# Scheduling of the queued norm and transpose steps inside the output-projection phases of the trunk's second half

A Trainium2 kernel in Tile, reviewed for correctness before it was run.

## The reference

~~~python
import jax, jax.numpy as jnp
from jax import lax
import numpy as np
D_MODEL = 1024
BATCH = 1
SEQ = 1024
DEPTH = 2
RNN_WIDTH = 1024
RNN_BLOCKS = 16
RNN_CONV = 4
LRU_C = 8.0
NSA_HEADS = 16
NSA_KV_HEADS = 4
HEAD_DIM = 64
GQA_REP = NSA_HEADS // NSA_KV_HEADS
CMP_BLOCK = 32
CMP_STRIDE = 16
CMP_HIDDEN = 128
SLC_BLOCK = 64
SLC_TOPK = 4
WINDOW = 256
Q_CHUNK = 64
FORCE_BONUS = 1.0e4
ROPE_THETA = 500000.0
ROPE_DIM = HEAD_DIM // 4
SC_WIDTH = D_MODEL
SC_CONV = 3
D_FF = 2816
FFN_CONV = 3
EPS = 1e-6
NEG = -1e30
AB_SPLITS = (RNN_WIDTH, RNN_WIDTH, NSA_HEADS * HEAD_DIM) + (NSA_KV_HEADS * HEAD_DIM,) * 6 + (3 * NSA_HEADS,)
AB_IN = sum(AB_SPLITS)
AB_MIX = RNN_WIDTH + NSA_HEADS * HEAD_DIM
kernel_name = 'hybrid_rglru_nsa_shortconv_trunk'
def rms_norm(x, g):
    xf = x.astype(jnp.float32)
    y = xf * lax.rsqrt(jnp.mean(xf * xf, axis=-1, keepdims=True) + EPS)
    return (y * g.astype(jnp.float32)).astype(x.dtype)
def causal_dwconv(x, w, b):
    K, C = w.shape
    y = lax.conv_general_dilated(x, w[:, None, :].astype(x.dtype), window_strides=(1,),
                                 padding=[(K - 1, 0)], dimension_numbers=('NWC', 'WIO', 'NWC'),
                                 feature_group_count=C)
    return y + b.astype(x.dtype)
def rope_partial(x, pos):
    half = ROPE_DIM // 2
    inv = jnp.power(jnp.float32(ROPE_THETA), -jnp.arange(half, dtype=jnp.float32) / half)
    ang = pos.astype(jnp.float32)[:, None] * inv[None, :]
    cos = jnp.cos(ang)[None, :, None, :]
    sin = jnp.sin(ang)[None, :, None, :]
    x1 = x[..., :half].astype(jnp.float32)
    x2 = x[..., half:ROPE_DIM].astype(jnp.float32)
    rot = jnp.concatenate([x1 * cos - x2 * sin, x2 * cos + x1 * sin], axis=-1).astype(x.dtype)
    return jnp.concatenate([rot, x[..., ROPE_DIM:]], axis=-1)
def rg_lru(x, w_r, b_r, w_i, b_i, lam):
    Bsz, T, W = x.shape
    xb = x.reshape(Bsz, T, RNN_BLOCKS, W // RNN_BLOCKS)
    r = jax.nn.sigmoid(jnp.einsum('btnc,ncd->btnd', xb, w_r).reshape(Bsz, T, W) + b_r)
    i = jax.nn.sigmoid(jnp.einsum('btnc,ncd->btnd', xb, w_i).reshape(Bsz, T, W) + b_i)
    log_a = -LRU_C * r.astype(jnp.float32) * jax.nn.softplus(-lam.astype(jnp.float32))
    a = jnp.exp(log_a)
    u = jnp.sqrt(-jnp.expm1(2.0 * log_a)) * (i * x).astype(jnp.float32)
    def combine(left, right):
        a1, b1 = left
        a2, b2 = right
        return a1 * a2, a2 * b1 + b2
    _, h = lax.associative_scan(combine, (a, u), axis=1)
    return h.astype(x.dtype)
def compress(t, pe, w1, w2):
    Bsz, T, G, hd = t.shape
    n_cmp = (T - CMP_BLOCK) // CMP_STRIDE + 1
    idx = np.arange(n_cmp)[:, None] * CMP_STRIDE + np.arange(CMP_BLOCK)[None, :]
    blk = t[:, idx] + pe[:, None, :].astype(t.dtype)
    blk = blk.transpose(0, 1, 3, 2, 4).reshape(Bsz, n_cmp, G, CMP_BLOCK * hd)
    return jax.nn.gelu(blk @ w1) @ w2, idx[:, -1]
def nsa(q, kc, vc, ks, vs, kw, vw, gate_logits, pe_k, pe_v, wk1, wk2, wv1, wv2):
    Bsz, T = q.shape[:2]
    G, R, hd = NSA_KV_HEADS, GQA_REP, HEAD_DIM
    scale = HEAD_DIM ** -0.5
    pos = jnp.arange(T)
    q_rot = rope_partial(q, pos)
    ks = rope_partial(ks, pos)
    kw = rope_partial(kw, pos)
    k_cmp, cmp_end = compress(kc, pe_k, wk1, wk2)
    v_cmp, _ = compress(vc, pe_v, wv1, wv2)
    n_cmp = k_cmp.shape[1]
    cmp_end = jnp.asarray(cmp_end)
    n_slc = T // SLC_BLOCK
    k_sel = min(SLC_TOPK, n_slc)
    cs = np.arange(n_cmp) * CMP_STRIDE
    js = np.arange(n_slc) * SLC_BLOCK
    overlap = jnp.asarray(((cs[:, None] < js[None, :] + SLC_BLOCK) &
                           (cs[:, None] + CMP_BLOCK > js[None, :])).astype(np.float32))
    ksb = ks.reshape(Bsz, n_slc, SLC_BLOCK, G, hd).transpose(0, 3, 1, 2, 4)
    vsb = vs.reshape(Bsz, n_slc, SLC_BLOCK, G, hd).transpose(0, 3, 1, 2, 4)
    kwp = jnp.pad(kw, ((0, 0), (WINDOW, 0), (0, 0), (0, 0)))
    vwp = jnp.pad(vw, ((0, 0), (WINDOW, 0), (0, 0), (0, 0)))
    bi = jnp.arange(Bsz)[:, None, None, None]
    gi = jnp.arange(G)[None, :, None, None]
    blk_ids = jnp.arange(n_slc)
    f32 = jnp.float32
    def chunk(args):
        qn, qr, gt, s = args
        t = s + jnp.arange(Q_CHUNK)
        qn5 = qn.reshape(Bsz, Q_CHUNK, G, R, hd)
        qr5 = qr.reshape(Bsz, Q_CHUNK, G, R, hd)
        sc = jnp.einsum('bqgrd,bngd->bgrqn', qn5, k_cmp, preferred_element_type=f32) * scale
        mask_c = cmp_end[None, :] <= t[:, None]
        p_c = jnp.where(mask_c, jax.nn.softmax(jnp.where(mask_c, sc, NEG), axis=-1), 0.0)
        o_c = jnp.einsum('bgrqn,bngd->bqgrd', p_c.astype(v_cmp.dtype), v_cmp, preferred_element_type=f32)
        imp = jnp.einsum('bgrqn,nj->bgqj', p_c, overlap)
        forced = (blk_ids[None, :] == 0) | (blk_ids[None, :] == (t // SLC_BLOCK)[:, None])
        imp = jnp.where(forced, imp + FORCE_BONUS, imp)
        imp = jnp.where(blk_ids[None, :] * SLC_BLOCK <= t[:, None], imp, NEG)
        _, sel = lax.top_k(imp, k_sel)
        kg = ksb[bi, gi, sel]
        vg = vsb[bi, gi, sel]
        ss = jnp.einsum('bqgrd,bgqkld->bgrqkl', qr5, kg, preferred_element_type=f32) * scale
        tok = sel[..., None] * SLC_BLOCK + jnp.arange(SLC_BLOCK)
        mask_s = (tok <= t[None, None, :, None, None])[:, :, None]
        ss = jnp.where(mask_s, ss, NEG)
        p_s = jax.nn.softmax(ss.reshape(ss.shape[:4] + (k_sel * SLC_BLOCK,)), axis=-1).reshape(ss.shape)
        o_s = jnp.einsum('bgrqkl,bgqkld->bqgrd', p_s.astype(vg.dtype), vg, preferred_element_type=f32)
        kwin = lax.dynamic_slice_in_dim(kwp, s, WINDOW + Q_CHUNK, axis=1)
        vwin = lax.dynamic_slice_in_dim(vwp, s, WINDOW + Q_CHUNK, axis=1)
        j = s - WINDOW + jnp.arange(WINDOW + Q_CHUNK)
        mask_w = (j[None, :] <= t[:, None]) & (j[None, :] > t[:, None] - WINDOW) & (j[None, :] >= 0)
        sw = jnp.einsum('bqgrd,bjgd->bgrqj', qr5, kwin, preferred_element_type=f32) * scale
        p_w = jax.nn.softmax(jnp.where(mask_w, sw, NEG), axis=-1)
        o_w = jnp.einsum('bgrqj,bjgd->bqgrd', p_w.astype(vwin.dtype), vwin, preferred_element_type=f32)
        g = jax.nn.sigmoid(gt.astype(f32)).reshape(Bsz, Q_CHUNK, G, R, 3)
        o = g[..., 0:1] * o_c + g[..., 1:2] * o_s + g[..., 2:3] * o_w
        return o.reshape(Bsz, Q_CHUNK, NSA_HEADS * hd).astype(q.dtype)
    n_chunk = T // Q_CHUNK
    to_chunks = lambda a: a.reshape((Bsz, n_chunk, Q_CHUNK) + a.shape[2:]).swapaxes(0, 1)
    starts = jnp.arange(n_chunk) * Q_CHUNK
    out = lax.map(chunk, (to_chunks(q), to_chunks(q_rot), to_chunks(gate_logits), starts))
    return out.swapaxes(0, 1).reshape(Bsz, T, NSA_HEADS * hd)
def mixer_ab(h, w_in, conv_w, conv_b, w_r, b_r, w_i, b_i, lam, pe_k, pe_v, wk1, wk2, wv1, wv2, w_out):
    Bsz, T, _ = h.shape
    splits = np.cumsum(AB_SPLITS)[:-1].tolist()
    xr, gr, q, kc, vc, ks, vs, kw, vw, gl = jnp.split(h @ w_in, splits, axis=-1)
    y_rnn = rg_lru(causal_dwconv(xr, conv_w, conv_b), w_r, b_r, w_i, b_i, lam) * jax.nn.gelu(gr)
    kv = lambda a: a.reshape(Bsz, T, NSA_KV_HEADS, HEAD_DIM)
    y_att = nsa(q.reshape(Bsz, T, NSA_HEADS, HEAD_DIM), kv(kc), kv(vc), kv(ks), kv(vs), kv(kw), kv(vw),
                gl.reshape(Bsz, T, NSA_HEADS, 3), pe_k, pe_v, wk1, wk2, wv1, wv2)
    return jnp.concatenate([y_rnn, y_att], axis=-1) @ w_out
def mixer_c(h, w_in, conv_w, conv_b, w_out):
    bg, cg, v = jnp.split(h @ w_in, 3, axis=-1)
    return (bg * causal_dwconv(cg * v, conv_w, conv_b)) @ w_out
def conv_ffn(h, w_gate, w_up, conv_w, conv_b, w_down):
    g = causal_dwconv(h @ w_gate, conv_w, conv_b)
    return (jax.nn.silu(g) * (h @ w_up)) @ w_down
def setup_inputs(seed: int = 0) -> dict:
    key = jax.random.key(seed)
    keys = iter(jax.random.split(key, 48))
    NE = (DEPTH + 1) // 2
    NO = DEPTH // 2
    f32 = jnp.float32
    def w(shape, fan_in, scale=1.0):
        return jax.random.normal(next(keys), shape, f32) * (scale * fan_in ** -0.5)
    def small(shape):
        return 0.02 * jax.random.normal(next(keys), shape, f32)
    def gain(shape):
        return 1.0 + small(shape)
    x = jax.random.normal(next(keys), (BATCH, SEQ, D_MODEL), f32)
    c = jax.random.normal(next(keys), (BATCH, D_MODEL), f32)
    a_target = jax.random.uniform(next(keys), (NE, RNN_WIDTH), f32, 0.9, 0.999)
    s = a_target ** (1.0 / LRU_C)
    lam = jnp.log(s) - jnp.log1p(-s)
    bw = RNN_WIDTH // RNN_BLOCKS
    return {
        'x': x,
        'c': c,
        'mod_w': w((DEPTH, D_MODEL, 6 * D_MODEL), D_MODEL, 0.5),
        'mod_b': small((DEPTH, 6 * D_MODEL)),
        'norm_mix_pre': gain((DEPTH, D_MODEL)),
        'norm_mix_post': gain((DEPTH, D_MODEL)),
        'norm_ffn_pre': gain((DEPTH, D_MODEL)),
        'norm_ffn_post': gain((DEPTH, D_MODEL)),
        'ab_w_in': w((NE, D_MODEL, AB_IN), D_MODEL),
        'ab_conv_w': w((NE, RNN_CONV, RNN_WIDTH), RNN_CONV),
        'ab_conv_b': small((NE, RNN_WIDTH)),
        'lru_w_r': w((NE, RNN_BLOCKS, bw, bw), bw),
        'lru_b_r': small((NE, RNN_WIDTH)),
        'lru_w_i': w((NE, RNN_BLOCKS, bw, bw), bw),
        'lru_b_i': small((NE, RNN_WIDTH)),
        'lru_lam': lam,
        'cmp_pe_k': small((NE, CMP_BLOCK, HEAD_DIM)),
        'cmp_pe_v': small((NE, CMP_BLOCK, HEAD_DIM)),
        'cmp_wk1': w((NE, CMP_BLOCK * HEAD_DIM, CMP_HIDDEN), CMP_BLOCK * HEAD_DIM),
        'cmp_wk2': w((NE, CMP_HIDDEN, HEAD_DIM), CMP_HIDDEN),
        'cmp_wv1': w((NE, CMP_BLOCK * HEAD_DIM, CMP_HIDDEN), CMP_BLOCK * HEAD_DIM),
        'cmp_wv2': w((NE, CMP_HIDDEN, HEAD_DIM), CMP_HIDDEN),
        'ab_w_out': w((NE, AB_MIX, D_MODEL), AB_MIX),
        'sc_w_in': w((NO, D_MODEL, 3 * SC_WIDTH), D_MODEL),
        'sc_conv_w': w((NO, SC_CONV, SC_WIDTH), SC_CONV),
        'sc_conv_b': small((NO, SC_WIDTH)),
        'sc_w_out': w((NO, SC_WIDTH, D_MODEL), SC_WIDTH),
        'ffn_w_gate': w((DEPTH, D_MODEL, D_FF), D_MODEL),
        'ffn_w_up': w((DEPTH, D_MODEL, D_FF), D_MODEL),
        'ffn_conv_w': w((DEPTH, FFN_CONV, D_FF), FFN_CONV),
        'ffn_conv_b': small((DEPTH, D_FF)),
        'ffn_w_down': w((DEPTH, D_FF, D_MODEL), D_FF),
    }
def reference(x, c, mod_w, mod_b, norm_mix_pre, norm_mix_post, norm_ffn_pre, norm_ffn_post,
              ab_w_in, ab_conv_w, ab_conv_b, lru_w_r, lru_b_r, lru_w_i, lru_b_i, lru_lam,
              cmp_pe_k, cmp_pe_v, cmp_wk1, cmp_wk2, cmp_wv1, cmp_wv2, ab_w_out,
              sc_w_in, sc_conv_w, sc_conv_b, sc_w_out,
              ffn_w_gate, ffn_w_up, ffn_conv_w, ffn_conv_b, ffn_w_down):
    c_act = jax.nn.silu(c)
    for i in range(DEPTH):
        mod = c_act @ mod_w[i] + mod_b[i]
        sh_m, sc_m, g_m, sh_f, sc_f, g_f = jnp.split(mod[:, None, :], 6, axis=-1)
        h = rms_norm(x, norm_mix_pre[i]) * (1.0 + sc_m) + sh_m
        if i % 2 == 0:
            e = i // 2
            y = mixer_ab(h, ab_w_in[e], ab_conv_w[e], ab_conv_b[e], lru_w_r[e], lru_b_r[e],
                         lru_w_i[e], lru_b_i[e], lru_lam[e], cmp_pe_k[e], cmp_pe_v[e],
                         cmp_wk1[e], cmp_wk2[e], cmp_wv1[e], cmp_wv2[e], ab_w_out[e])
        else:
            o = i // 2
            y = mixer_c(h, sc_w_in[o], sc_conv_w[o], sc_conv_b[o], sc_w_out[o])
        x = x + (1.0 + g_m) * rms_norm(y, norm_mix_post[i])
        h = rms_norm(x, norm_ffn_pre[i]) * (1.0 + sc_f) + sh_f
        y = conv_ffn(h, ffn_w_gate[i], ffn_w_up[i], ffn_conv_w[i], ffn_conv_b[i], ffn_w_down[i])
        x = x + (1.0 + g_f) * rms_norm(y, norm_ffn_post[i])
    return x
_drawn_inputs = setup_inputs
def setup_inputs(seed=0):
    import zlib
    import numpy as np
    out = dict(_drawn_inputs(seed))
    spreads = {}
    factors = {'norm_ffn_post': 3.247,
     'lru_b_r': 8.0,
     'lru_b_i': 7.04,
     'cmp_pe_k': 26.403,
     'cmp_pe_v': 8.0,
     'sc_conv_b': 6.196,
     'ffn_conv_b': 3.384}
    for name, (base, spread) in spreads.items():
        noise = np.random.default_rng([zlib.crc32(name.encode()), seed]).standard_normal(out[name].shape)
        drawn = base * np.exp(spread * noise) if base else spread * noise
        out[name] = __import__('jax').numpy.asarray(drawn.astype(out[name].dtype))
    for name, factor in factors.items():
        out[name] = (out[name] * factor).astype(out[name].dtype)
    return out
~~~

## The kernel before

This version deadlocked:

~~~text
DeadlockException: Deadlock detected!
Tile x_19107 (needed by I-19108, InstDMACopy from kernel.py::242) is waiting for a slot of tag 'y4' of pool 'y' (bufs=1); all of that tag's slots are held by x_19045.
Tile y_18913 (needed by I-18914, InstTensorCopy from kernel.py::1312) is waiting for a slot of tag 'y0' of pool 'y' (bufs=1); all of that tag's slots are held by y_18508.
Tile y_18917 (needed by I-18918, InstTensorCopy from kernel.py::1312) is waiting for a slot of tag 'y2' of pool 'y' (bufs=1); all of that tag's slots are held by y_18512.
Tile x_19138 (needed by I-19139, InstDMACopy from kernel.py::242) is waiting for a slot of tag 'y5' of pool 'y' (bufs=1); all of that tag's slots are held by x_19076.
Tile mm_18941 (needed by I-18942, InstMatmult from kernel.py::1128) is waiting for a slot of tag 'mm' (without tag= or offset=, a tile's tag is its name) of pool 'psF' (bufs=4); all of that tag's slots are held by mm_18670, mm_18671, mm_18921, mm_18922.
Tile w_st_19166 (needed by I-19167, InstDMACopy from kernel.py::138) is waiting for a slot of tag 'w_st' (without tag= or offset=, a tile's tag is its name) of pool 'w' (bufs=3); all of that tag's slots are held by w_st_18802, w_st_18865, w_st_18927.
If the tiles on a line above must be live at the same time, raise bufs= for their tag or give some of them another tag.
  line 1470, in kernel: with _tile.TileContext(nc, schedule_with_timeline_sim=True) as tc:
~~~

Parts that the change does not touch are left out, as marked.

~~~python
import math
from contextlib import ExitStack
import itertools
import numpy as np
import concourse.bass as bass
import concourse.tile as tile
from concourse import mybir
from concourse._compat import with_exitstack
FT = mybir.dt.float32
FR = mybir.dt.float32r
BF = mybir.dt.bfloat16
AF = mybir.ActivationFunctionType
OP = mybir.AluOpType
AX = mybir.AxisListType
PSUM = bass.MemoryType.PSUM
DRAM = bass.MemoryType.DRAM
T = 1024
D = 1024
NT = 8
NH = 16
NG = 4
HD = 64
FF = 2816
NF = FF // 128
NCMP = 64
NBLK = 16
NEG = -1e30
LRU_C = 8.0
EPS = 1e-6
# ... lines 30 to 42 left out
COL, NCOL = _col_layout()
N_SMALL, N_MID = COL["wk2"][0], COL["win"][0]
def _unit_order():
# ... lines 46 to 59 left out
    for n, u in enumerate(ab):
        order.append(u)
        if u[0] == "ab" and later and n > 0:
            order.append(later.pop(0))
    order.extend(later)
    for g in range(4):
# ... lines 66 to 69 left out
    def ffn(i, mods):
        for f in range(NF):
            order.extend([("fg", i, f), ("fu", i, f)])
            for _ in range(2 if f % 8 == 7 else 1):
                if mods and f > 0:
                    order.append(mods.pop(0))
        out(("fd", i), NF)
    ffn(0, mod(0, 5) + mod(1, 1, 0))
    mods = mod(1, 2, 4, 3)
    for c in range(4):
        for us in ((8 + 2 * c, 16 + 2 * c), (9 + 2 * c, 17 + 2 * c), (2 * c, 2 * c + 1)):
            order.extend(("sc", u) for u in us)
            if c + us[0] > 8:
                order.extend(mods.pop(0) for _ in range(2))
    order.extend(mods)
    out(("sco",), 8)
    ffn(1, mod(1, 5))
    return order
UNITS = _unit_order()
UNIT_AT = {u: i for i, u in enumerate(dict.fromkeys(UNITS))}
GATES = ("ab", 36)
N_FIRST = 19
# ... lines 92 to 95 left out
class K:
# ... lines 97 to 101 left out
    def pool(self, name, bufs=1, **kw):
        return self.tc.tile_pool(name=name, bufs=bufs, reuse_waits="tile", **kw)
# ... lines 104 to 119 left out
    def w_first(self, i):
        return i < N_FIRST and i % (self.n0 + self.ns) < self.n0
    def w_room(self):
        i = self.w_dma_n
# ... lines 124 to 126 left out
    def w_pump(self, ahead):
        upto = min(len(UNITS), self.w_next + ahead)
        while True:
            moved = False
            while self.w_dma_n < len(UNITS) and self.w_room():
                i = self.w_dma_n
                if self.w_first(i):
                    st = self.p_w0.tile([128, 1024], FT, name="w_st0", bufs=self.n0)
                else:
                    st = self.p_w.tile([128, 1024], FT, name="w_st", bufs=self.ns)
# ... lines 137 to 141 left out
            while self.w_split_n < upto and self.w_split_n < self.w_dma_n:
# ... lines 143 to 147 left out
                prev = [k for k in range(i) if not _is_raw(UNITS[k])]
                if len(prev) >= self.nw and prev[-self.nw] not in self.w_used:
                    break
                hi = self.p_wx.tile([128, 1024], FR, name="w_hi", bufs=self.nw)
                lo = self.p_wx.tile([128, 1024], FR, name="w_lo", bufs=self.nw)
                st = self.w_st.pop(i)
                if UNITS[i] == GATES:
                    h3, s3 = (x.rearrange("p (k n) -> p k n", n=128) for x in (hi, st))
# ... lines 156 to 181 left out
    def w_free(self, i, pump=0):
        if _is_raw(UNITS[i]):
            self.w_done.add(i)
            self.w_st.pop(i)
        else:
            self.w_hl.pop(i)
        self.w_used.add(i)
        if pump:
# ... lines 190 to 209 left out
    def mods_here(self, limit=99):
        n = 0
        while n < limit and self.w_next < len(UNITS) and _is_mod(UNITS[self.w_next]):
            self.mod_unit(*UNITS[self.w_next][1:])
            n += 1
            if n % 8 == 5 and self.mod_due:
                self.mod_due.pop()()
        if self.mod_due:
            self.mod_due.pop()()
    def mod_col(self, gain, i, v):
        c = self.p_sm.tile([128, 8], FT, name="rowc", bufs=2)
# ... lines 221 to 230 left out
    def rstd(self, x, junk):
        nc = self.nc
        v = self.p_sm.tile([128, 1], FT, name="rs_v", bufs=8)
        nc.scalar.activation(junk, x, AF.Square, accum_out=v)
        nc.vector.tensor_scalar(v, v, 1.0 / D, EPS, op0=OP.mult, op1=OP.add)
        r = self.p_sm.tile([128, 1], FT, name="rs_r", bufs=8)
# ... lines 237 to 268 left out
    def y_tile(self, n, name="y"):
        return self.p_y.tile([128, 1024], FT, name=name, tag=f"y{n}")
    def run(self):
        nc, tc, ctx, aps = self.nc, self.tc, self.ctx, self.aps
        self.p_c = ctx.enter_context(tc.tile_pool(name="const", bufs=1))
        self.p_sm = ctx.enter_context(tc.tile_pool(name="small", bufs=2))
        self.p_w = ctx.enter_context(tc.tile_pool(name="w", bufs=4))
        es_wx = ExitStack()
        self.p_wx = es_wx.enter_context(self.pool("wx"))
        self.p_d = ctx.enter_context(tc.tile_pool(name="dram", bufs=1, space=DRAM))
        self.colt = self.p_c.tile([128, N_SMALL], FT, name="colt")
        o = COL["ident"][0]
        self.ident = self.colt[:, o:o + 128]
        self.win = self.p_c.tile([128, 384], FT, name="win")
        self.mhalf = self.p_c.tile([128, 1], FT, name="mhalf")
        nc.vector.memset(self.mhalf, -0.5)
        self.modc = self.p_c.tile([128, 2, 48], FT, name="modc")
        self.cact = self.p_c.tile([128, 8], FT, name="cact")
        self.w_init(3, 5)
        self.d_x = [self.p_d.tile([T, D], FT, name=f"d_x{i}") for i in range(3)]
        self.d_q = self.p_d.tile([NH, 2, HD, T], FT, name="d_q")
        self.d_k = self.p_d.tile([2, NG, 2, HD, T], FT, name="d_k")
        self.d_v = self.p_d.tile([2, NG, 128, NT * 2 * HD], FT, name="d_v")
        self.d_pg = self.p_d.tile([NG, NT, 128, 4, NCMP], FT, name="d_pg")
        self.d_rn = self.p_d.tile([8, 128, 2, T], FT, name="d_rn")
        self.d_act = [self.p_d.tile([n, 128, T], FT, name=f"d_act{i}") for i, n in enumerate((NF, 8, NF))]
# ... lines 295 to 308 left out
    def mixer_ab_in(self, es, es_kv):
# ... lines 310 to 313 left out
        self.vcmp = p_ac.tile([128, NG, 2, HD], FR, name="vcmp")
        self.gates = p_ac.tile([128, NT, 48], FT, name="gates")
        self.sel = p_ac.tile([128, NG, NT, NBLK], FT, name="sel")
        self.psbig = lambda: p_ps.tile([128, 2, 512], FT, name="mm")
        self.ps1 = lambda: p_ps.tile([128, 2, 512], FT, name="mm")[:, 0, :]
        h_hi = p_h.tile([128, 8, T], FR, name="hh")
        h_lo = p_h.tile([128, 8, T], FR, name="hl")
# ... lines 321 to 323 left out
        mkbig = lambda p, two: lambda name, dt=FT: p.tile([128, 1024], dt, name=name, bufs=2 if name in two else 1)
        with self.pool("wkA0") as p:
            xs = []
            xt = p.tile([128, 8, T], FT, name="xt")
            self.new_macc = lambda v: self.p_sm.tile([128, D], FT, name="macc", bufs=1)
            self.p_w0, self.n0 = p, 2
            for tt in range(NT):
                xs.append(p.tile([128, D], FT, name="xs", bufs=8))
# ... lines 332 to 340 left out
            A = p.tile([128, 8], FT, name="A0")
# ... lines 342 to 355 left out
            def mod_k(k, h, ui, w):
                st = w.rearrange("p (k n) -> p k n", n=256)
                if h == 0:
                    mas[k] = p.tile([128, 2, 2, 128], FT, name="ma", bufs=2)
# ... lines 360 to 379 left out
            def h_k(k):
                sc, sh = A[:, k:k + 1], self.modc[:, 0, k:k + 1]
                hf = p.tile([128, D], FT, name="xs", bufs=8)
# ... lines 383 to 389 left out
            def part(want, k):
# ... lines 391 to 395 left out
                for n, (st, mv, m) in enumerate(parts):
                    for h in range(2):
                        nc.tensor.matmul(ps[:m, h, :], st[:, k, :m], mv[h][:, k, :],
                                         start=(k == 0 and n == 0), stop=(k == 7 and n == len(parts) - 1))
            def next_unit():
                u = UNITS[self.w_next]
# ... lines 402 to 408 left out
            for tt in range(NT):
                x_tile(tt)
            while UNITS[self.w_next][0] == "modk" or len(opened) < 3:
                while len(wait) > 1:
                    h_k(wait.pop(0))
                next_unit()
            while wait:
                h_k(wait.pop(0))
        sp8 = p_ac.tile([128, 2, 8], FT, name="sp8")
        spt = p_ac.tile([128, 6, 8], FT, name="spt")
# ... lines 419 to 437 left out
        colt2 = p.tile([128, N_MID - N_SMALL], FT, name="colt2")
# ... lines 439 to 463 left out
        KCW = T + 16
        es_r = ExitStack()
        kcp = es_r.enter_context(self.pool("kc"))
        bdk = [p.tile([128, NG, 128], FR, name=f"bdk{b}") for b in range(2)]
        vcmp = self.vcmp
        z = p.tile([128, 128], FT, name="z")
# ... lines 470 to 473 left out
        for nm in ("wk2", "wv2"):
            n = COL[nm][1]
            hi, lo = p.tile([128, n], FR, name=nm + "h"), p.tile([128, n], FR, name=nm + "l")
# ... lines 477 to 479 left out
        def kc_unit(b, t):
            if t == 0:
                kcs[b] = []
                for e in range(2):
                    x = kcp.tile([128, NG, KCW], FR, name=f"kc{e}")
# ... lines 485 to 500 left out
        def compress(b):
# ... lines 502 to 505 left out
            ba = p.tile([128, 128], FT, name="cba")
# ... lines 507 to 521 left out
            bs = p.tile([128, 1], FT, name="cbias")
# ... lines 523 to 525 left out
            gh, gl_ = p.tile([128, 256], FR, name="cgh"), p.tile([128, 256], FR, name="cgl")
# ... lines 527 to 588 left out
        cs = rp.tile([128, 2, T], FT, name="cs")
        nc.sync.dma_start(cs, aps["rope"])
        def rope(rows, n):
            xs = []
            for x in range(2):
                a = rp.tile([128, T], FT, name=f"ra{x}")
                b = rp.tile([128, T], FT, name="ru")
# ... lines 596 to 600 left out
            for x in range(2):
                t = rp.tile([128, T], FT, name="rt")
                u = rp.tile([128, T], FT, name="ru")
# ... lines 604 to 606 left out
                hi = rp.tile([128, T], FR, name="rh")
                lo = rp.tile([128, T], FR, name="rl")
# ... lines 609 to 615 left out
        def q_cmp(j, qh, ql):
# ... lines 617 to 625 left out
            def trans():
# ... lines 627 to 635 left out
                mx = p.tile([128, 16], FT, name="cmx")
# ... lines 637 to 640 left out
                sr = p.tile([128, 16], FT, name="csr")
# ... lines 642 to 645 left out
                if j % 2 == 0:
                    imps[g] = p.tile([128, NT, NCMP + 4], FT, name="imp")
# ... lines 648 to 660 left out
        def topk(g):
            im = imps[g]
            n = NT - 2
            s = p.tile([128, 5, n, NBLK], FT, name="tk")
            m8 = p.tile([128, n, 8], FT, name="tkm")
            c = p.tile([128, 2, n], FT, name="tkn")
# ... lines 667 to 694 left out
        def flush():
            while due:
                self.tick += 1
                run_due()
# ... lines 699 to 724 left out
        def conv(j):
            ps = unit(("ab", j))
            X = flat(ps)
# ... lines 728 to 742 left out
        def rnn(j, xc, xh, xl, gg):
            ui, bd = self.w_get(("lru", j))
            bh, bl = p.tile([128, 256], FR, name="bdh", bufs=1), p.tile([128, 256], FR, name="bdl", bufs=1)
# ... lines 746 to 792 left out
    def load_k(self, g):
        ks = []
        for b in range(2):
            t = self.p_kv.tile([128, 2, T], FT, name=f"k{b}", bufs=2 if b == 0 else 1)
# ... lines 797 to 800 left out
    def load_v(self, g):
        vs = []
        for b in range(2):
            t = self.p_kv.tile([128, NT, 2, HD], FT, name=f"v{b}", bufs=1)
# ... lines 805 to 807 left out
    def unit_load(self, g, qt):
        nc, p = self.nc, self.p_kv
        nk = 128 * (qt + 1)
        q = p.tile([128, 4, 128], FT, name="q", bufs=2)
        nc.sync.dma_start(q, self.d_q[4 * g:4 * g + 4, :, :, qt * 128:(qt + 1) * 128].rearrange("h e d t -> (e d) h t"))
        pg = p.tile([128, 4, NCMP], FT, name="pg", bufs=2)
        nc.sync.dma_start(pg, self.d_pg[g, qt])
        return {"g": g, "qt": qt, "q": q.bitcast(FR), "pg": pg, "nk": nk}
    def attention(self, es):
# ... lines 817 to 823 left out
        self.junk = lambda: p2.tile([128, D], BF, name="junk")
        mk_pb = lambda: p2.tile([128, 1024], FT, name="pb", bufs=4)
        mk_ol = lambda: p2.tile([64, 4, 128], FT, name="ol", bufs=1)
        mk_of = lambda: p2.tile([128, 2, 128], FT, name="of", bufs=1)
        mk_oc = lambda: p2.tile([128, 2, 2, 128], FR, name="oc", bufs=2)
        for f in (mk_pb, self.junk, mk_ol, mk_of, mk_oc):
            f()
        p2.tile([128, 512], FT, name="dummy", bufs=1)
        self.ps1 = lambda: p_dn.tile([128, 512], FT, name="dn")
# ... lines 833 to 843 left out
        def down_half(tt, h, ws, ah, al, s):
            ps = p_dn.tile([128, 512], FT, name="dn")
# ... lines 846 to 852 left out
        def rn_load(c, tt):
            t = p.tile([128, 2, 2, 128], FT, name="rn", bufs=3)
# ... lines 855 to 857 left out
        def filler(c, ws):
            tts = [qt for _, qt in self.order[8 * c:8 * c + 8]]
            rn_load(c, tts[0])
            for n, tt in enumerate(tts):
                if n < 7:
                    rn_load(c, tts[n + 1])
                t = rn.pop((c, tt))
                for h in range(2):
                    yield lambda h=h, t=t, tt=tt: down_half(tt, h, ws, t[:, :, 0, :], t[:, :, 1, :], slice(0, 128))
        def score_steps(st):
            g, qt, nk, q = (st[k] for k in ("g", "qt", "nk", "q"))
            bt = p.tile([128, T], FT, name="bt", bufs=1)
# ... lines 870 to 877 left out
            for hp in range(2):
                mx = p.tile([128, 2, 4], FT, name="mx", bufs=3)
                sm = p.tile([128, 2, 2], FT, name="sm", bufs=3)
                for hh in range(2):
                    h = 2 * hp + hh
                    P = mk_pb() if qt >= 4 else p.tile([128, 512], FT, name="ps", bufs=4)
                    W = p.tile([128, 384], FT, name="pw", bufs=8)
                    st["P"].append(P)
                    st["W"].append(W)
                    def scores(h=h, hh=hh, P=P, W=W, mx=mx, sm=sm):
                        prev = -3e38
                        for c0 in range(0, nk, 512):
                            n = min(512, nk - c0)
                            ps = p_s.tile([128, 512], FT, name="s")
# ... lines 892 to 897 left out
                        ps = p_s.tile([128, 512], FT, name="s")
# ... lines 899 to 909 left out
                def norm(hp=hp, sm=sm):
                    nc.vector.reciprocal(sm, sm)
                    nc.vector.tensor_tensor(sm, sm, gates[:, qt, 4 * g + 2 * hp:4 * g + 2 * hp + 2, 1:3], op=OP.mult)
                    for hh in range(2):
                        P, W = st["P"][2 * hp + hh], st["W"][2 * hp + hh]
# ... lines 915 to 917 left out
        def pv_steps(st):
# ... lines 919 to 923 left out
            O = p_o.tile([128, 4, 128], FT, name="o")
            last = len(items) - 1
            def tr(n):
                kind, k = items[n]
                ps = p_t.tile([128, 4, 128], FT, name="t")
# ... lines 929 to 937 left out
                hi = p2.tile([128, 4, 128], FR, name="pth", bufs=3)
# ... lines 939 to 942 left out
                else:
                    lo = p2.tile([128, 4, 128], FR, name="ptl", bufs=3)
                    nc.vector.tensor_tensor(lo, ps, hi.bitcast(FT), op=OP.subtract)
                    tiles[n] = (hi, lo)
            def pv(n):
                kind, k = items[n]
                hi, lo = tiles.pop(n)
                if kind == "c":
                    v = self.vcmp[:, g]
# ... lines 952 to 984 left out
        for n, (g, qt) in enumerate(units):
# ... lines 986 to 1004 left out
            for _ in pvs:
                k += 1
                while done_s < ns and done_s * npv <= k * ns:
                    f = next(sc, None)
                    if f:
                        f()
                    done_s += 1
                while done_f < nf and (done_f + 1) * npv <= (k + 1) * nf:
                    f = next(fill[g], None)
                    if f:
# ... lines 1015 to 1022 left out
            if g == NG - 1:
                if n % 8 == 0:
                    rowG = self.p_sm.tile([128, D], FT, name="macc", bufs=1)
                    self.row(rowG, "mix_post0", 0, 2)
                    bx = self.p_kv.tile([128, 2, T], FT, name="k0", bufs=2)
# ... lines 1028 to 1034 left out
    def rest(self, es):
# ... lines 1036 to 1040 left out
        self.psbig = lambda: p_ps.tile([128, 2, 512], FT, name="mm")
        self.ps1 = lambda: p_ps.tile([128, 2, 512], FT, name="mm")[:, 0, :]
        self.junk = lambda: p_j.tile([128, D], BF, name="junk")
        half = lambda h: slice(512 * h, 512 * h + 512)
        def slot(n, name, dt=FR):
            return p_h.tile([128, 2, 1024], dt, name=name, tag=f"s{n}")
        wt = {}
        def wsplit(src):
            hi, lo = p_x.tile([128, 512], FR, name="xh", bufs=10), p_x.tile([128, 512], FR, name="xl", bufs=10)
# ... lines 1050 to 1095 left out
        def phases():
            fg = lambda i: [(("fg", i, f), ("fu", i, f)) for f in range(NF)]
            sc = [p for c in range(4) for p in ((8 + 2 * c, 16 + 2 * c), (9 + 2 * c, 17 + 2 * c), (2 * c, 2 * c + 1))]
            out = lambda kind, n: [kind + (dh, fp) for _ in range(2) for dh in range(2) for fp in range(n // 2)]
            return [fg(0), out(("fd", 0), NF), [(("sc", a), ("sc", b)) for a, b in sc], out(("sco",), 8), fg(1), out(("fd", 1), NF)]
        def all_jobs():
            for n, us in enumerate(phases()):
# ... lines 1103 to 1107 left out
        def jobs_upto(n):
            while done[0] < n and next(jobs, None) is not None:
                done[0] += 1
        def job_count(n):
            return sum((2 if m % 2 else 7) * len(us) for m, us in enumerate(phases()[:n]))
        BLK = {b: 2 * n for n, b in enumerate(("B11", "B21", "B22", "T1", "T2", "T3", "T4"))}
# ... lines 1114 to 1130 left out
        def h_first(th, AB, tmp=None, ks=range(8)):
            for k in ks:
# ... lines 1133 to 1136 left out
                hf = tmp[k % 4] if tmp else p_x.tile([128, 512], FT, name="hf", tag="xl" if k % 2 else "xh", bufs=10)
                affine(hf, ps, AB, k)
                bsplit(("B11", "B21")[k // 4], k % 4, hf, k % 2 == 0)
        def h_second(th, AB):
            new_blocks(("B22", "T1", "T2", "T3", "T4"))
            sub, add = (lambda o, a, b: nc.vector.tensor_tensor(o, a, b, op=OP.subtract)), (lambda o, a, b: nc.vector.tensor_tensor(o, a, b, op=OP.add))
            for k in range(4):
# ... lines 1144 to 1146 left out
                X, Z = (self.y_tile(4 + n + 2 * (k % 2), "hx") for n in range(2))
# ... lines 1148 to 1153 left out
                sub(x12, x12, h("B11", 0))
                sub(x12, x12, h("B11", 1))
                bsplit("T1", k, x12)
                sub(z, x22, x12)
                bsplit("T2", k, z)
                bsplit("T3", k, z3)
                sub(x12, h("B21", 0), z)
                add(x12, x12, h("B21", 1))
                bsplit("T4", k, x12, True)
        class Pair:
            def __init__(s, u, n, ts):
                s.u, s.n, s.ts = u, n, ts
                s.steps = iter((s.p1, s.e1, s.p2, s.e2, s.p6, s.e6, s.p5, s.e5, s.p7, s.e7, s.p3, s.e3, s.p4, lambda: None))
                s.left = 7
            def step(s):
                next(s.steps)()
                next(s.steps)()
                s.left -= 1
            def early(s):
                s.p1()
                s.p2()
                s.steps = iter((lambda: (s.e1(), s.e2()), s.p6, s.e6, s.p5, s.e5, s.p7, s.e7, s.p3, s.e3, s.p4, lambda: None))
                s.left = 5
            def late(s):
                next(s.steps)()
            def prod(s, bank, w, b, start):
                wh, wl = (x.rearrange("p (k n) -> p k n", n=128) for x in wt.pop((s.u[0], w)))
                bh, bl = hb[b]
                n = 0
                for k in range(4):
                    for st, mv in ((wh, bh), (wh, bl), (wl, bh)):
                        nc.tensor.matmul(s.ps[:, bank, :], st[:, k, :], mv[:, k, :], start=start and n == 0, stop=n == 11,
                                         skip_group_check=True)
                        n += 1
            def p1(s):
                s.ps = self.psbig()
                s.a, s.c = s.ps[:, 0, :], s.ps[:, 1, :]
                s.prod(0, "A11", "B11", True)
            def e1(s):
                s.G = self.y_tile(4 + s.n % 2, "G")
                s.G1, s.G2 = (s.G[:, half(h)] for h in s.ts)
                nc.scalar.copy(s.G1, s.a)
            def p2(s):
                s.prod(1, "A12", "B21", True)
            def e2(s):
                nc.vector.tensor_tensor(s.G1, s.c, s.G1, op=OP.add)
            def p6(s):
                s.prod(0, "S2", "T2", False)
            def e6(s):
                nc.scalar.copy(s.G2, s.a)
            def p5(s):
                s.prod(1, "S1", "T1", True)
            def e5(s):
                s.U = self.y_tile(2 + s.n % 2, "U")[:, :512]
                nc.scalar.copy(s.U, s.c)
            def p7(s):
                s.prod(0, "S3", "T3", False)
            def e7(s):
                nc.vector.tensor_tensor(s.U, s.a, s.U, op=OP.add)
            def p3(s):
                s.prod(1, "S4", "B22", False)
            def e3(s):
                nc.vector.tensor_tensor(s.G2, s.c, s.G2, op=OP.add)
            def p4(s):
                s.prod(0, "A22", "T4", False)
        def up_phase(ph, ts, post, first, extra):
            us = phases()[ph]
            base = job_count(ph)
            end = job_count(ph + 1)
            ps = [Pair(u, n, ts) for n, u in enumerate(us)]
            jobs_upto(base + 9)
            ps[0].early()
            ps[1].early()
            first()
            ps[0].late()
            ps[1].late()
            at = base + 4
            for n, p in enumerate(ps):
                while p.left:
                    jobs_upto(min(at + 10, end + 8))
                    p.step()
                    at += 1
                    if n == len(ps) - 1:
                        extra(7 - p.left)
                post(n, p)
        acts = {}
        def act_load(d, n, th, fp):
            at = fp if th == 0 else 4 + (fp + 7) % 10 if n == NF else 4 + fp
            if at < 14 and fp < 10 or th == 0:
                t = slot(at, "act")
                hi, lo = t[:, 0, :], t[:, 1, :]
            else:
                hi, lo = (self.p_y.tile([128, 1024], FR, name="act", tag=f"y{6 + e}") for e in range(2))
            v = lambda x: x.rearrange("p (f t) -> p f t", f=2)
            nc.sync.dma_start(v(lo.bitcast(FT)), d[2 * fp:2 * fp + 2, :, half(th)].rearrange("f p t -> p f t"))
            nc.scalar.copy(hi, lo.bitcast(FT))
            self.pool_sub(lo, lo.bitcast(FT), hi.bitcast(FT))
            for e in range(2):
                acts[th, 2 * fp + e] = (v(hi)[:, e, :], v(lo)[:, e, :])
        def conv(acc, G, cw, cb):
            nc.scalar.activation(acc, G, AF.Identity, scale=cw(2), bias=cb)
            for s in (1, 2):
                nc.vector.scalar_tensor_tensor(acc[:, s:], G[:, :T - s], cw(2 - s), acc[:, s:], op0=OP.mult, op1=OP.add)
        def post_ffn(i, d):
            def post(f, p):
                acc = self.y_tile(f % 2, "acc")
                conv(acc, p.G, lambda k: self.col(f"ffn_cw{i}", k * NF + f), self.col(f"ffn_cb{i}", f))
                nc.scalar.activation(acc, acc, AF.Silu)
                a1, a2 = (acc[:, half(h)] for h in p.ts)
                nc.vector.tensor_tensor(a1, a1, p.a, op=OP.mult)
                nc.vector.tensor_tensor(a2, a2, p.U, op=OP.mult)
                nc.sync.dma_start(d[f], acc)
            return post
        def post_sc(d):
            accs = {}
            def post(n, p):
                c, e = divmod(n, 3)
                if e < 2:
                    j = 2 * c + e
                    nc.vector.tensor_tensor(p.G1, p.G1, p.a, op=OP.mult)
                    nc.vector.tensor_tensor(p.G2, p.G2, p.U, op=OP.mult)
                    acc = accs[j] = self.y_tile(e, "acc")
                    conv(acc, p.G, lambda k: self.col("sc_cw", k * 8 + j), self.col("sc_cb", j))
                    return
                a, b = accs.pop(2 * c), accs.pop(2 * c + 1)
                b1, b2 = (b[:, half(h)] for h in p.ts)
                nc.vector.tensor_tensor(b1, b1, p.a, op=OP.mult)
                nc.vector.tensor_tensor(a, a, p.G, op=OP.mult)
                nc.vector.tensor_tensor(b2, b2, p.U, op=OP.mult)
                nc.sync.dma_start(d[2 * c], a)
                nc.sync.dma_start(d[2 * c + 1], b)
            return post
        def out_phase(ph, d, n, norm, src, dst, nxt):
            us = phases()[ph]
            base = job_count(ph)
            end = job_count(ph + 1)
            loads = iter([(th, fp) for th in range(2) for fp in range(n // 2)])
            at = 0
            def load_upto(th, fp):
                while (th, fp) not in loaded:
                    x = next(loads)
                    if x not in loaded:
                        act_load(d, n, *x)
                        loaded.add(x)
            self.mods_here()
            rowG = self.p_sm.tile([128, D], FT, name="macc", bufs=1)
            self.row(rowG, *norm)
            AB = mods_of(*nxt) if nxt else None
            self.y = [None] * NT
            between = []
            def mm(ps, th, dh, f, q, w):
                for k, (st, mv) in enumerate(((0, 0), (0, 1), (1, 0))):
                    nc.tensor.matmul(ps[q // 2][:, q % 2, :], acts[th, f][st][:, q * 128:(q + 1) * 128], w[mv],
                                     start=f == 0 and k == 0, stop=f == n - 1 and k == 2, skip_group_check=True)
            def keep(ps, th, dh, q):
                tt = 4 * th + q
                if dh == 0:
                    self.y[tt] = self.y_tile(q)
                nc.scalar.copy(self.y[tt][:, half(dh)], ps[q // 2][:, q % 2, :])
            def norms(tt):
                self.bnd1(tt, rowG, src, dst, self.y_tile(4 + tt % 2, "x"), nxt is None)
            for th in range(2):
                for dh in range(2):
                    ps = [self.psbig() for _ in range(2)]
                    tail = 4 if (th, dh) == (1, 1) else 0
                    ws = {}
                    for f in range(n):
                        for a in range(6):
                            if (th, f + a) < (1, n):
                                x = (th, (f + a) // 2) if f + a < n else (th + 1, (f + a - n) // 2)
                                if x[0] < 2 and (dh == 1 or x[0] == th):
                                    load_upto(*x)
                        jobs_upto(min(base + at + 8, end + (2 if nxt else 0)))
                        u = us[at // 2]
                        ws[f] = wt.pop((u, f))
                        at += 1
                        if f < n - tail:
                            for q in range(4):
                                mm(ps, th, dh, f, q, ws[f])
                            ws.pop(f)
                        if between and th == 1:
                            between.pop(0)()
                    for q in range(4):
                        for f in sorted(ws):
                            mm(ps, th, dh, f, q, ws[f])
                        keep(ps, th, dh, q)
                        if dh == 1 and th == 1:
                            while between:
                                between.pop(0)()
                            norms(4 + q)
                    if (th, dh) == (0, 1):
                        between += [lambda: None] + [lambda tt=tt: norms(tt) for tt in range(4) for _ in range(1)]
                        if nxt:
                            between += [lambda k=k: h_first(0, AB, ks=(k,)) for k in range(8)]
            acts.clear()
            loaded.clear()
            return AB
        def mods_of(i, gain, v_sc, v_sh):
            return self.mod_col(gain, i, v_sc), self.modc[:, i, v_sh * 8:v_sh * 8 + 8]
        loaded = set()
        def acts_ahead(d, n):
            def extra(step):
                for fp in {2: (0, 1), 4: (2,)}.get(step, ()):
                    act_load(d, n, 0, fp)
                    loaded.add((0, fp))
            return extra
        AB = mods_of(0, "ffn_pre0", 4, 3)
        t = slot(6, "hf", FT).rearrange("p a (b n) -> p (a b) n", n=512)
        tmp = [t[:, k, :] for k in range(4)]
        h_first(1, AB, tmp, range(2))
        self.bnd1(*self.last, aps["x"], self.d_x[0], slot(12, "x", FT)[:, 0, :])
        jobs_upto(2)
        h_first(1, AB, tmp, range(2, 8))
        up_phase(0, (1, 0), post_ffn(0, self.d_act[0]), lambda: h_second(0, AB), acts_ahead(self.d_act[0], NF))
        AB = out_phase(1, self.d_act[0], NF, ("ffn_post0", 0, 5), self.d_x[0], self.d_x[1], (1, "mix_pre1", 1, 0))
        up_phase(2, (0, 1), post_sc(self.d_act[1]), lambda: h_second(1, AB), acts_ahead(self.d_act[1], 8))
        AB = out_phase(3, self.d_act[1], 8, ("mix_post1", 1, 2), self.d_x[1], self.d_x[2], (1, "ffn_pre1", 4, 3))
        up_phase(4, (0, 1), post_ffn(1, self.d_act[2]), lambda: h_second(1, AB), acts_ahead(self.d_act[2], NF))
        out_phase(5, self.d_act[2], NF, ("ffn_post1", 1, 5), self.d_x[2], aps["out"], None)
def score_steps_run(it):
    for f in it:
        f()
        yield
@with_exitstack
def trunk_kernel(ctx, tc, aps, stop_after=None, dbg=None):
    K(ctx, tc, aps, stop_after, dbg).run()
def _cols_of(v):
    v = np.asarray(v, np.float32)
    return v.reshape(-1, 128).T
def host_arrays(inp):
    f = lambda k: np.asarray(inp[k], np.float32)
    cols = np.zeros((128, NCOL), np.float32)
    def put(name, a):
        o, n = COL[name]
        cols[:, o:o + n] = a
    put("c", _cols_of(f("c")[0]))
    for i in range(2):
        put(f"mod_b{i}", _cols_of(f("mod_b")[i]))
        for a, b in (("mix_pre", "norm_mix_pre"), ("mix_post", "norm_mix_post"),
                     ("ffn_pre", "norm_ffn_pre"), ("ffn_post", "norm_ffn_post")):
            put(f"{a}{i}", _cols_of(f(b)[i]))
        put(f"ffn_cw{i}", np.concatenate([_cols_of(f("ffn_conv_w")[i, k]) for k in range(3)], 1))
        put(f"ffn_cb{i}", _cols_of(f("ffn_conv_b")[i]))
    put("ab_cw", np.concatenate([_cols_of(f("ab_conv_w")[0, k]) for k in range(4)], 1))
    put("ab_cb", _cols_of(f("ab_conv_b")[0]))
    put("b_r", _cols_of(f("lru_b_r")[0]))
    put("b_i", _cols_of(f("lru_b_i")[0]))
    put("lam", _cols_of(f("lru_lam")[0]))
    put("pe_k", _cols_of(f("cmp_pe_k")[0]))
    put("pe_v", _cols_of(f("cmp_pe_v")[0]))
    put("sc_cw", np.concatenate([_cols_of(f("sc_conv_w")[0, k]) for k in range(3)], 1))
    put("sc_cb", _cols_of(f("sc_conv_b")[0]))
    put("wk2", np.concatenate([f("cmp_wk2")[0]] * 2, 1))
    put("wv2", f("cmp_wv2")[0])
    put("ident", np.eye(128, dtype=np.float32))
    q = np.arange(128)[:, None]
    k = np.arange(384)[None, :] - 256
    put("win", np.where((k <= q) & (k > q - 256), 0.0, NEG))
    t = (np.arange(NT)[None, :, None] * 128 + np.arange(128)[:, None, None])
    n = np.arange(NCMP)[None, None, :]
    put("cmask", np.where(16 * n + 31 <= t, 0.0, NEG).reshape(128, -1))
    b = np.arange(NBLK)[None, None, :]
    tkc = np.where((b == 0) | (b == t // 64), 1.0e4, 0.0) + np.where(b * 64 <= t, 0.0, NEG)
    put("tkc", tkc[:, 2:].reshape(128, -1))
    put("rst", np.broadcast_to(np.where(np.arange(96) % 16 == 0, 0.0, 1.0), (128, 96)))
    j = np.arange(128) % 8
    inv = np.power(np.float32(500000.0), -(j.astype(np.float32)) / np.float32(8)).astype(np.float32)
    ang = (np.arange(T, dtype=np.float32)[None, :] * inv[:, None]).astype(np.float32)
    rope = np.stack([np.cos(ang), np.sin(ang)], 1).astype(np.float32)
    wr, wi = f("lru_w_r")[0], f("lru_w_i")[0]
    lru = np.zeros((8, 128, 256), np.float32)
    for s in range(2):
        r = slice(64 * s, 64 * s + 64)
        lru[:, r, 64 * s:64 * s + 64] = wr[s::2]
        lru[:, r, 128 + 64 * s:192 + 64 * s] = wi[s::2]
    ab = f("ab_w_in")[0]
    ab = np.concatenate([ab, np.zeros((D, 4736 - ab.shape[1]), np.float32)], 1)
    srcs = {"ab": ab, "sc": f("sc_w_in")[0]}
    rows = f("ab_w_out")[0]
    mw, fg, fu, fd = f("mod_w"), f("ffn_w_gate"), f("ffn_w_up"), f("ffn_w_down")
    k1 = {"k1": f("cmp_wk1")[0], "v1": f("cmp_wv1")[0]}
    wu = np.empty((len(set(UNITS)), 128, 1024), np.float32)
    ktile = lambda w, n: w[:, n * 128:(n + 1) * 128].reshape(8, 128, 128).transpose(1, 0, 2).reshape(128, 1024)
    for u, i in UNIT_AT.items():
        if u[0] == "lru":
            wu[i] = 0
            wu[i, :, :256] = lru[u[1]]
        elif u[0] in srcs:
            wu[i] = ktile(srcs[u[0]], u[1])
        elif u[0] == "abo":
            wu[i] = rows[u[1] * 128:(u[1] + 1) * 128]
        elif u[0] in ("fd", "sco"):
            w = fd[u[1]] if u[0] == "fd" else f("sc_w_out")[0]
            dh, fp = u[-2:]
            w = w[fp * 256:(fp + 1) * 256, dh * 512:(dh + 1) * 512]
            wu[i] = w.reshape(2, 128, 512).transpose(1, 0, 2).reshape(128, 1024)
        elif u[0] in k1:
            wu[i] = ktile(k1[u[0]][u[1] * 1024:(u[1] + 1) * 1024], 0)
        elif u[0] == "modk":
            w = mw[0][u[2] * 512:(u[2] + 1) * 512, :2048].reshape(4, 128, 2, 8, 128)[:, :, :, u[1]]
            wu[i] = w.transpose(1, 0, 2, 3).reshape(128, 1024)
        elif u[0] == "mod":
            wu[i] = mw[u[1]][u[3] * 128:(u[3] + 1) * 128, u[2] * 1024:(u[2] + 1) * 1024]
        else:
            wu[i] = ktile((fg if u[0] == "fg" else fu)[u[1]], u[2])
    return {"x": np.ascontiguousarray(f("x")[0]), "cols": cols, "rope": rope, "wu": wu}
def kernel(**inputs):
    import concourse.bacc as _bacc
    import concourse.tile as _tile
    from concourse.bass_utils import run_bass_kernel_spmd as _run
    nc = _bacc.Bacc("TRN2", target_bir_lowering=False, num_devices=1)
    arrays, aps = {}, {}
    for name, a in host_arrays(inputs).items():
        arrays[f"in_{name}_dram"] = a
        aps[name] = nc.dram_tensor(f"in_{name}_dram", a.shape, mybir.dt.from_np(a.dtype), kind="ExternalInput").ap()
    aps["out"] = nc.dram_tensor("out_0_dram", (T, D), FT, kind="ExternalOutput").ap()
    with _tile.TileContext(nc, schedule_with_timeline_sim=True) as tc:
        trunk_kernel(tc, aps)
    r = _run(nc, [arrays], core_ids=[0])
    return r.results[0]["out_0_dram"].reshape(1, T, D)
~~~

## The change

In `out_phase`, the norms of the first four row tiles and the eight `h_first` steps for the next layer are queued in `between` and interleaved with the second token half's matmuls. The change takes two queued items per weight step when `n` is 8 and one when it is `NF`, and empties the queue before the second half's results are kept. The first half's `y0` to `y3` tiles are thus finished with before the second half asks for the same slots. The arithmetic is untouched and the order of the tail is simplified.

~~~diff
--- before.py
+++ after.py
@@ -1330,20 +1330,21 @@
                         if f < n - tail:
                             for q in range(4):
                                 mm(ps, th, dh, f, q, ws[f])
                             ws.pop(f)
-                        if between and th == 1:
-                            between.pop(0)()
+                        for _ in range(1 if n == NF else 2):
+                            if between and th == 1:
+                                between.pop(0)()
+                    while between:
+                        between.pop(0)()
                     for q in range(4):
                         for f in sorted(ws):
                             mm(ps, th, dh, f, q, ws[f])
                         keep(ps, th, dh, q)
                         if dh == 1 and th == 1:
-                            while between:
-                                between.pop(0)()
                             norms(4 + q)
                     if (th, dh) == (0, 1):
-                        between += [lambda: None] + [lambda tt=tt: norms(tt) for tt in range(4) for _ in range(1)]
+                        between += [lambda: None] + [lambda tt=tt: norms(tt) for tt in range(4)]
                         if nxt:
                             between += [lambda k=k: h_first(0, AB, ks=(k,)) for k in range(8)]
             acts.clear()
             loaded.clear()
~~~

## The check

The check is the build for the chip, then a run in the instruction-level simulator with its race detector on. The run must end, and the outputs must be finite and agree with the reference within bounds. The ways it can end:

A. it passes
B. a data race: two accesses to the same memory (SBUF, PSUM or DRAM) that nothing orders, a PSUM bank conflict among them
C. a semaphore race: a wait that different increments can meet, or an increment or clear that is not ordered with a wait and can change what the wait sees
D. deadlock or hang: instructions wait on each other for ever, whether the build finds the cycle, the simulator stops, or the run times out
E. NaN or inf turns up in an output or on the way
F. wrong values: finite, but they differ from the reference by more than the check allows
G. a read of memory that was never written or still holds another tile's data, or an access out of bounds
H. the build refuses the kernel: no space, an operand or instruction that the hardware rules do not allow, or a check of the builder such as low-precision accumulation
I. the chip stops the program with an error

## The review, before the run

The rule applied here: tiles of one tag are first written in code order. A slot deadlock therefore needs a point, in code order, where live tiles plus the new one exceed `bufs`.

**y0 to y3 (bufs=1), the reported fault.** `keep` calls `self.y_tile(q)` at `dh == 0` for both token halves. Row tiles 0 to 3 are written in (0,0) and (0,1), then read by `norms(0..3)`. The message implies that the queued `h_first(0, …)` steps read them too.
- The queue holds 1 + 4 + 8 = 13 entries.
- Before, with `n` = 8, trip (1,0) took only 8, so five `h_first` steps followed `keep` in the code.
- The new `y0` tile then waited on those steps, and they waited for an `mm` slot. Two slots were held by (1,0), whose `keep` was blocked, and two by (1,1). This matches the four holders listed.
- Now `range(1 if n == NF else 2)` allows 16 takes. Step f=0 takes the dummy and norm 0, f=1 norms 1 and 2, f=2 norm 3 and k=0, and f=6 takes k=7.
- With `NF` there are 22 takes for 13 entries, or for 5 when `nxt` is None.
- The `while between` before `keep` covers any remainder. It runs for every (th, dh), but the queue is filled only after (0,1) and is empty in (0,0) and (0,1). No norm runs early.

**mm (4 slots of two banks each).** In (1,0), `ps` holds two. Each `h_first` step apparently takes one and releases it after `affine`. The (1,1) pair is requested after the last `h_first`. Demand stays within four.

**xh/xl (bufs=10).** `jobs_upto(base + at + 8)` leaves eight weights live. The current one is used and dropped before the queue is served, so seven remain. The two `hf` tiles of one step have opposite parity, hence different tags. The peak is about eight. In the (1,1) tail, four held weights plus two ahead make six.

**s0 to s13.** `h_first` writes B11 and B21 in s0 to s3. First-half activations for `n` = 8 occupy s0 to s3, last read in (0,1). Second-half ones are at `4 + fp`, s4 to s7. For `NF` they are in s4 to s13, with fp=10 in y6/y7. No overlap; all released in code order.

**y4/y5.** `norms` loads x there, alternating by parity, and each is finished before its next use. `h_second` and `G` follow later in the code.

**rowG, AB.** `macc` (bufs=1) is last read by `norms(7)`; the next phase's mod units come after that. `AB` is fetched before the loops and still lives across `h_second`.

**Phases not reached by the earlier schedule.** Phase 4 repeats the structure of phases 0 and 2: early pairs, `h_second`, then `late`. Phase 5 repeats phase 1 without `h_first`. No new slot demand is visible.

**Seven-product algebra.** `p1`, `p6`, `p7`, `p4` accumulate in bank 0. `p2` starts bank 1; `p5` starts it again and `p3` adds. G1 = P1+P2, G2 = P1+P6+P5+P3 and U = P1+P6+P7+P5. T4 is built as B21 − T2, so adding `p4` gives the fourth block. The signs agree. Each bank is a full 512 fp32 columns, so `start=True` in one cannot clear the other's written bits (the Trainium skill's PSUM page).

**Races, operands, reads.** Tile orders SBUF, PSUM and DRAM tile accesses; there are no hand semaphores. The `post` multiplies take at most one PSUM input each. Both `dh` halves of y are written before `norms`.

**Numerics.** Three hi/lo products per block, unchanged by this edit. The combined sums lose little accuracy.

**Least trust.** The part not shown, `bnd1` and the head of `h_first`. If y tiles 0 to 3 had a reader after (1,0), the same wait would return. Phase 1 uses the same sequence, drains its queue in (1,0), and is absent from the deadlock message, which argues against that. End-to-end values of the last phases are unproven, as the previous version never ran.

A 0.72, B 0.03, C 0.01, D 0.10, E 0.01, F 0.08, G 0.02, H 0.02, I 0.01

Forecast: A.

## The result

The version read memory that it had not written, or went out of bounds.

~~~text
RuntimeError: Attempt to read data for sbuf tensor modc_73 (id: 9) accessed memory that's uninitialized
~~~

## The repair

A later version passed the same check. Against the failing version:

~~~diff
--- before.py
+++ after.py
@@ -67,25 +67,26 @@
     def out(kind, n):
         for th in range(2):
             order.extend(kind + (dh, fp) for dh in range(2) for fp in range(n // 2))
     def ffn(i, mods):
         for f in range(NF):
             order.extend([("fg", i, f), ("fu", i, f)])
             for _ in range(2 if f % 8 == 7 else 1):
                 if mods and f > 0:
                     order.append(mods.pop(0))
+        order.extend(mods)
         out(("fd", i), NF)
     ffn(0, mod(0, 5) + mod(1, 1, 0))
     mods = mod(1, 2, 4, 3)
     for c in range(4):
         for us in ((8 + 2 * c, 16 + 2 * c), (9 + 2 * c, 17 + 2 * c), (2 * c, 2 * c + 1)):
             order.extend(("sc", u) for u in us)
-            if c + us[0] > 8:
+            if c > 0 or us[0] > 8:
                 order.extend(mods.pop(0) for _ in range(2))
     order.extend(mods)
     out(("sco",), 8)
     ffn(1, mod(1, 5))
     return order
 UNITS = _unit_order()
 UNIT_AT = {u: i for i, u in enumerate(dict.fromkeys(UNITS))}
 GATES = ("ab", 36)
 N_FIRST = 19
~~~

## Which parts matter

Each of these was run through the same check:

- only the part of the repair at lines 76 to 76 (from `out(("fd", i), NF)`) of the failing version: passed the check
- only the part of the repair at lines 82 to 82 (from `if c + us[0] > 8:`) of the failing version: read memory that it had not written, or went out of bounds, as before

## Why

The fault is in `_unit_order`, in lines that the change did not touch. A modulation vector of kind `mod` comes as eight units. `host_arrays` slices `mw[u[1]][u[3] * 128:(u[3] + 1) * 128, …]`, and 1024 rows make eight slices of 128. So `ffn(0, mod(0, 5) + mod(1, 1, 0))` hands over 3 × 8 = 24 units.

The loop in `ffn` does not place them all. It takes `2 if f % 8 == 7 else 1` per trip, and only where `if mods and f > 0:` holds.
- f = 0 places none.
- f = 1 to 21 place one each, which is 21.
- f = 7 and f = 15 place one more each, which brings the total to 23.

One unit stays in `mods`. After the loop comes `out(("fd", i), NF)`, and the list is dropped with no error. The sequence for the short convolution ends its own loop with `order.extend(mods)`; `ffn` has no such line.

If `mod` lists its vectors in argument order, each with its eight slices in order, the placement is as follows. Vector (0, 5) is complete at f = 7. Vector (1, 1) is complete with the first take at f = 15. Vector (1, 0) gets the second take at f = 15 and those of f = 16 to 21, which is seven of its eight units. The eighth is never in `UNITS`, so `mods_here`, which walks `UNITS`, never reaches it.

The consumer is the call of `out_phase` for phase 1 with `nxt` equal to `(1, "mix_pre1", 1, 0)`. `mods_of` returns `self.modc[:, i, v_sh * 8:v_sh * 8 + 8]`, here columns 0 to 7 of layer 1, the shift of the next pre-norm. `h_first` passes it to `affine(hf, ps, AB, k)`. If `mod_unit` writes `modc` only once a vector's eight units are summed, as the `macc` accumulator suggests, those columns were never written. That yields the message about `modc_73`.

The kernel before had the same unit order. Its slot deadlock, found while the schedule was made, stopped it before any read could run. The edit to `between` removed that deadlock and so exposed this read; it did not create it.

In the repair, the line `order.extend(mods)` before `out(("fd", i), NF)` is the cure. It puts the 24th unit into the order ahead of the down-projection units. The run with this part alone passed. It supplies the missing data rather than silencing the check. For `ffn(1, mod(1, 5))` it adds nothing, because eight units fit in the loop.

The other line, `if c > 0 or us[0] > 8:`, has nothing to do with the fault; alone it failed as before. The old condition holds for 8 of the 12 pairs and places 16 of 24 units; the new one holds for 10 and places 20. In both forms the existing `order.extend(mods)` there places the rest, so only their position moves.

The message names neither the columns of `modc` nor the reading instruction. The bodies of `mod` and `mod_unit` are left out, so the exact vector rests on argument order. That one unit is lost rests on the count and on the part run.

## On a chip

Yes, by the code: the dropped unit holds 128 rows of a modulation weight, so, if `mod_unit` writes `modc` only for a complete vector, the shift that `affine` applies before layer 1 would be whatever bytes lay in `modc`, and the output would very likely be wrong with no error raised. No run on a chip is shown.

## The review in hindsight

The step that stopped short is "`AB` is fetched before the loops and still lives across `h_second`." It checked how long `AB` lives and never asked whether the columns of `modc` behind it had been written. On whether memory is written before it is read, the paragraph on races, operands and reads covered only the y tiles: "Both `dh` halves of y are written before `norms`."

The count was open to reading. `host_arrays` gives eight units per vector, the call in `_unit_order` passes three vectors, and the loop in `ffn` places 21 + 2 = 23. The missing `order.extend(mods)` also stands out beside the one in the short-convolution sequence. The review counted takes from `between` against its entries, but did not do the same for `mods`.

It did note that "the previous version never ran", yet applied this to values and gave G only 0.02. A kernel stopped while its schedule was made has had none of its reads tested, in changed lines or unchanged ones.

The work on the deadlock held up: with the queue drained before `keep`, scheduling finished and the simulator reached a read.

## What to carry to other kernels

When a fix lets a kernel get past a build-time deadlock for the first time, review the unchanged code too, since no read in it has yet been tested. Where work items are popped from a list inside a loop with a condition, count pops against items and check that something takes the remainder; here 23 pops for 24 items lost one silently. For each column of a persistent tile that is read, name the item that writes it and confirm that the item is in the issued order ahead of the read.
